# A change to a kernel

A Trainium2 kernel in Tile for eight cores. Each change is traced through the code before it is run; then its result is given, and at the end why.

## The inputs

From the reference program:

~~~python
D_MODEL = 1024
BATCH = 1
SEQ = 1024
DEPTH = 1
HEAD_DIM = 64
N_Q_HEADS = 8
N_KV_HEADS = 2
Q_PER_KV = N_Q_HEADS // N_KV_HEADS
ATTN_WIDTH = N_Q_HEADS * HEAD_DIM
KV_WIDTH = N_KV_HEADS * HEAD_DIM
WINDOW = 128
BLOCK = 128
N_BUCKETS = 32
MAX_DISTANCE = 128
CONV_WIDTH = D_MODEL - ATTN_WIDTH
CONV_GROUPS = 8
CONV_K = 3
IN_PROJ_WIDTH = ATTN_WIDTH + 2 * KV_WIDTH + 3 * CONV_WIDTH
D_FF = -(-8 * D_MODEL // (3 * 256)) * 256
N_MOD = 6
EPS = 1e-6
NEG_INF = -1e30
kernel_name = "hymba_swa_sink_shortconv_adaln_block"
_drawn_inputs = setup_float32
def setup_float32(seed: int = 0) -> dict:
    key = jax.random.key(0)
    ks = jax.random.split(key, 20)
    f32 = jnp.float32
    n = lambda k, shape, scale: (jax.random.normal(k, shape, f32) * scale)
    return {
        "x": n(ks[0], (BATCH, SEQ, D_MODEL), 1.0),
        "c": n(ks[1], (BATCH, D_MODEL), 1.0),
        "rel_bias": n(ks[2], (N_BUCKETS, N_Q_HEADS), 0.5),
        "w_ada": n(ks[3], (DEPTH, D_MODEL, N_MOD * D_MODEL), D_MODEL ** -0.5),
        "b_ada": n(ks[4], (DEPTH, N_MOD * D_MODEL), 0.01),
        "g_norm1": 1.0 + n(ks[5], (DEPTH, D_MODEL), 0.02),
        "w_in": n(ks[6], (DEPTH, D_MODEL, IN_PROJ_WIDTH), D_MODEL ** -0.5),
        "sinks": n(ks[7], (DEPTH, N_Q_HEADS), 1.0),
        "conv_w": n(ks[8], (DEPTH, CONV_K, CONV_WIDTH), CONV_K ** -0.5),
        "g_attn_out": 1.0 + n(ks[9], (DEPTH, ATTN_WIDTH), 0.02),
        "g_conv_out": 1.0 + n(ks[10], (DEPTH, CONV_WIDTH), 0.02),
        "w_out": n(ks[11], (DEPTH, D_MODEL, D_MODEL), D_MODEL ** -0.5),
        "g_norm2": 1.0 + n(ks[12], (DEPTH, D_MODEL), 0.02),
        "w_gu": n(ks[13], (DEPTH, D_MODEL, 2 * D_FF), D_MODEL ** -0.5),
        "w_down": n(ks[14], (DEPTH, D_FF, D_MODEL), D_FF ** -0.5),
        "g_final": 1.0 + n(ks[15], (D_MODEL,), 0.02),
    }
def setup_float32(seed=0):
    import zlib
    import numpy as np
    out = dict(_drawn_inputs(seed))
    spreads = {}
    factors = {'b_ada': 3.245,
     'g_norm1': 3.761,
     'sinks': 29.827,
     'g_attn_out': 69.672,
     'g_conv_out': 68.246,
     'g_norm2': 14.32,
     'g_final': 21.585}
    for name, (base, spread) in spreads.items():
        noise = np.random.default_rng([zlib.crc32(name.encode()), seed]).standard_normal(out[name].shape)
        drawn = base * np.exp(spread * noise) if base else spread * noise
        out[name] = __import__('jax').numpy.asarray(drawn.astype(out[name].dtype))
    for name, factor in factors.items():
        out[name] = (out[name] * factor).astype(out[name].dtype)
    return out
def setup_inputs():
    return {k: jnp.asarray(v).astype(jnp.bfloat16) for k, v in setup_float32(0).items()}
~~~

## The kernel

This version passes the check below.

~~~python
import numpy as np
import ml_dtypes
import concourse.bass as bass
from concourse import mybir
AF = mybir.ActivationFunctionType
ALU = mybir.AluOpType
AX = mybir.AxisListType
BF = mybir.dt.bfloat16
F32 = mybir.dt.float32
ALL8 = ("core_a", "core_b", "hbm")
HP = (0, 2, 1, 3)
GROUPS = [list(range(8))]
NEG = -1e30
EPS = 1e-6
F32R = mybir.dt.float32r
def input_shard_spec():
    return {
        "c": (None, ALL8),
        "w_ada": (None, ALL8, None),
        "w_down": (None, ALL8, None),
    }
def _bucket(d):
    import math
    if d < 16:
        return d
    v = 16 + int(np.float32(np.log(np.float32(d) / np.float32(16))) / np.float32(math.log(128 / 16)) * np.float32(16))
    return min(v, 31)
def _consts():
    bf = ml_dtypes.bfloat16
    ident = np.eye(128, dtype=np.float32)
    p = np.arange(128)
    bd = (p[:, None] // 8 == p[None, :] // 8).astype(np.float32)
    oh = np.zeros((33, 383), np.float32)
    for i in range(383):
        d = 255 - i
        if 0 <= d < 128:
            oh[_bucket(d), i] = 1.0
        else:
            oh[32, i] = NEG
    flags = np.zeros((8, 2), np.float32)
    for r in range(8):
        first = (r >> 1) == 0
        flags[r] = (NEG, 0.0) if first else (0.0, 1.0)
    ohp = np.zeros((128, 384), np.float32)
    ohp[0:33, 0:383] = oh
    cb = np.concatenate([ident, bd, ohp], axis=1).astype(bf)
    return cb, flags
def kernel(tc, ins, outs):
    nc = tc.nc
    out = outs[0]
    cb_np, flags_np = _consts()
    cb_d = nc.inline_tensor(cb_np, name="k_consts")
    fl_d = nc.inline_tensor(flags_np, name="k_flags")
    ext_d = nc.dram_tensor("ext_bias", [128, 4 * 383], BF)
    from contextlib import ExitStack
    with ExitStack() as es:
        pool = es.enter_context(tc.sbuf_pool(name="main", bufs=1))
        work = es.enter_context(tc.sbuf_pool(name="work", bufs=2))
        mm = es.enter_context(tc.psum_pool(name="mm", bufs=4))
        big = es.enter_context(tc.psum_pool(name="big", bufs=2))
        def mmt(shape, dt=F32, nm="mm"):
            return mm.tile(shape, dt, name=nm, tag="mm")
        def bgt(shape, dt=F32, nm="bg"):
            return big.tile(shape, dt, name=nm, tag="big")
        pid = nc.sync.partition_id()
        g = pid % 2
        t = pid // 2
        T = lambda shape, dt, nm: pool.tile(shape, dt, name=nm)
        nc.scalar.preload_act_table_set("natural_log_exp_and_others")
        c_t = T([128, 1], BF, "c_t")
        wa = T([128, 6144], BF, "wa")
        wada = ins["w_ada"][0]
        nc.scalar.dma_start(out=c_t[:], in_=ins["c"][:, :].rearrange("o (p f) -> (o p) f", f=1))
        nc.sync.dma_start(out=wa[:, 0:1024], in_=wada[:, 0:1024])
        nc.scalar.dma_start(out=wa[:, 1024:2048], in_=wada[:, 1024:2048])
        xin = T([128, 3, 1024], BF, "xin")
        x = ins["x"][0]
        halo = (t * 2 + 7) % 8
        nc.sync.dma_start(out=xin[:, 1:3, :], in_=x[bass.ds(t * 256, 256), :].rearrange("(b p) f -> p b f", p=128))
        nc.sync.dma_start(out=xin[:, 0, :], in_=x[bass.ds(halo * 128, 128), :])
        win = ins["w_in"][0].rearrange("(k p) f -> p k f", p=128)
        wq = T([128, 8, 256], BF, "wq")
        nc.sync.dma_start(out=wq[:], in_=win[:, :, bass.ds(g * 256, 256)])
        wkk = T([128, 8, 2, 64], BF, "wkk")
        nc.sync.dma_start(out=wkk[:, :, 0], in_=win[:, :, bass.ds(g * 64 + 512, 64)])
        wv = T([128, 8, 64], BF, "wv")
        nc.sync.dma_start(out=wv[:], in_=win[:, :, bass.ds(g * 64 + 640, 64)])
        wcv = T([128, 3, 8, 256], BF, "wcv")
        for s in (2, 1, 0):
            nc.sync.dma_start(out=wcv[:, s], in_=win[:, :, bass.ds(g * 256 + 768 + 512 * s, 256)])
        nc.sync.dma_start(out=wa[:, 2048:6144], in_=wada[:, 2048:6144])
        xo = T([128, 1024], BF, "xo")
        nc.sync.dma_start(out=xo[:], in_=x.rearrange("(b r) f -> b r f", r=128)[:, bass.ds(pid * 16, 16), :])
        wo = T([128, 8, 1024], BF, "wo")
        nc.sync.dma_start(out=wo[:], in_=ins["w_out"][0].rearrange("(k p) f -> p k f", p=128))
        wg = T([128, 8, 352], BF, "wg")
        wu = T([128, 8, 352], BF, "wu")
        wgu = ins["w_gu"][0].rearrange("(k p) f -> p k f", p=128)
        nc.sync.dma_start(out=wg[:], in_=wgu[:, :, bass.ds(pid * 352, 352)])
        nc.sync.dma_start(out=wu[:], in_=wgu[:, :, bass.ds(pid * 352 + 2816, 352)])
        wd = T([128, 3, 1024], BF, "wd")
        nc.sync.dma_start(out=wd[:, 0:2, :], in_=ins["w_down"][0][0:256, :].rearrange("(k p) f -> p k f", p=128))
        nc.sync.dma_start(out=wd[0:96, 2, :], in_=ins["w_down"][0][256:352, :])
        cb = T([128, 640], BF, "cb")
        nc.gpsimd.dma_start(out=cb[:], in_=cb_d[:, :])
        ident = cb[:, 0:128]
        oh = cb[0:33, 256:639]
        pidp = nc.gpsimd.partition_id()
        gp_ = pidp % 2
        rb = T([33, 4], BF, "rb")
        nc.vector.memset(rb[:], 1.0)
        sv = T([128, 128], BF, "sv")
        nc.vector.memset(sv[:], 0.0)
        nc.gpsimd.dma_start(out=rb[0:32, :], in_=ins["rel_bias"][:, bass.ds(gp_ * 4, 4)])
        nc.gpsimd.dma_start(out=sv[0:48, :], in_=ins["b_ada"][0].rearrange("(r p) -> r p", p=128))
        nc.gpsimd.dma_start(out=sv[48:56, :], in_=ins["g_norm1"][0].rearrange("(r p) -> r p", p=128))
        sk = T([128, 4], BF, "sk")
        fl = T([128, 2], F32, "fl")
        nc.gpsimd.dma_start(out=fl[:], in_=fl_d[bass.ds(pidp, 1), :].broadcast_to([128, 2]))
        nc.gpsimd.dma_start(out=sk[:], in_=ins["sinks"][:, bass.ds(gp_ * 4, 4)].broadcast_to([128, 4]))
        nc.gpsimd.dma_start(out=sv[72:78, :], in_=ins["conv_w"][0][:, bass.ds(gp_ * 256, 256)].rearrange("k (c p) -> k c p", p=128))
        for nm_, r0, n_ in (("g_norm2", 56, 8), ("g_attn_out", 64, 4), ("g_conv_out", 68, 4)):
            nc.scalar.dma_start(out=sv[r0:r0 + n_, :], in_=ins[nm_][0].rearrange("(r p) -> r p", p=128))
        nc.scalar.dma_start(out=sv[78:86, :], in_=ins["g_final"].rearrange("(r p) -> r p", p=128))
        mod_s = [T([128, 16], F32, "mod_s0"), T([128, 32], F32, "mod_s1")]
        mod_r = [T([128, 8, 16], F32, "mod_r0"), T([128, 8, 32], F32, "mod_r1")]
        m_s = [T([128, 8, 4, 16], BF, f"m_s{i}") for i in range(2)]
        m_r = [T([128, 8, 4, 16], BF, f"m_r{i}") for i in range(2)]
        h_s = [T([128, 8, 32], BF, f"h_s{i}") for i in range(4)]
        h_r = [T([128, 8, 8, 32], BF, f"h_r{i}") for i in range(4)]
        _ys = [T([128, 1024], BF, f"y_s{i}") for i in range(2)]
        y_s = [_ys[(b // 2) % 2] for b in range(8)]
        y_r = [T([128, 8, 128], BF, f"y_r{i}") for i in range(8)]
        _os = [T([128, 128], BF, f"o_s{i}") for i in range(2)]
        o_s = [_os[(b // 2) % 2] for b in range(8)]
        o_r = [T([128, 1024], BF, f"o_r{i}") for i in range(8)]
        shared = [z[:] for z in (*mod_r, *m_r, *h_r, *y_r, *o_r)]
        cc = es.enter_context(tc.collective(replica_groups=GROUPS, sems=24, shared_outs=shared))
        sems = list(cc.sems)
        def send(dst, src, **pat):
            s = sems.pop(0)
            inc = cc.remote_dma_broadcast_einops(dst, src, remote_sem=s, **pat)
            cc.wait_inc(s, inc, acquire=[dst])
        mhalf = T([128, 1], F32, "mhalf")
        nc.vector.memset(mhalf[:], -0.5)
        epst = T([128, 1], F32, "epst")
        nc.vector.memset(epst[:], EPS)
        def rstd(o, ss, tmp, scale):
            nc.scalar.activation(tmp, ss, AF.Ln, scale=scale, bias=epst[:, 0:1])
            nc.scalar.activation(o, tmp, AF.Exp, scale=-0.5)
        ones = T([128, 128], BF, "ones")
        nc.vector.memset(ones[:], 1.0)
        ce = T([128, 1], F32, "ce")
        cond = T([128, 1], BF, "cond")
        nc.scalar.activation(ce[:], c_t[:], AF.Exp, scale=-1.0)
        nc.vector.tensor_scalar(ce[:], ce[:], 1.0, None, op0=ALU.add)
        nc.vector.reciprocal(ce[:], ce[:])
        nc.vector.tensor_tensor(cond[:], c_t[:], ce[:], op=ALU.mult)
        def mod_part(i, lo, n):
            ps = mmt([128, n], nm=f"modps{i}")
            for m in range(n):
                nc.tensor.matmul(ps[:, m:m + 1], lhsT=wa[:, (lo + m) * 128:(lo + m + 1) * 128], rhs=cond[:], start=True, stop=True)
            nc.vector.tensor_copy(mod_s[i][:], ps[:])
            send(mod_r[i][:], mod_s[i][:], repeat="R p f -> S p R f")
        mod_part(0, 0, 16)
        ext = work.tile([128, 4, 383], BF, name="ext", tag="xn")
        rbb = T([33, 4, 128], BF, "rbb")
        nc.vector.tensor_copy(rbb[:], rb[:].unsqueeze(2).broadcast_to([33, 4, 128]))
        for h in range(4):
            extp = mmt([128, 383], nm="extp")
            nc.tensor.matmul(extp[:], lhsT=rbb[:, HP[h]], rhs=oh, start=True, stop=True)
            nc.vector.tensor_copy(ext[:, h], extp[:])
        nc.gpsimd.dma_start(out=ext_d[:, :], in_=ext[:].rearrange("p h i -> p (h i)"))
        bias = T([128, 4, 256], BF, "bias")
        bias0 = T([128, 4, 256], BF, "bias0")
        nc.gpsimd.dma_start(out=bias[:], in_=bass.AP(ext_d, 127, [[4 * 383 - 1, 128], [383, 4], [1, 256]]))
        svp = mmt([128, 128], BF, "svp")
        nc.tensor.transpose(svp[:], sv[:], ident)
        svt = T([128, 86], F32, "svt")
        nc.vector.tensor_copy(svt[:], svp[:, 0:86])
        sk32 = T([128, 4], F32, "sk32")
        nc.vector.tensor_copy(sk32[:].rearrange("p (b a) -> p b a", a=2), sk[:].rearrange("p (a b) -> p b a", b=2))
        mod = T([128, 48], F32, "mod")
        def mod_reduce(i, lo, n):
            nc.vector.tensor_reduce(mod[:, lo:lo + n], mod_r[i][:].rearrange("p r f -> p f r"), axis=AX.X, op=ALU.add)
            nc.vector.tensor_tensor(mod[:, lo:lo + n], mod[:, lo:lo + n], svt[:, lo:lo + n], op=ALU.add)
        identr = T([128, 128], F32R, "identr")
        nc.vector.tensor_copy(identr[:], ident)
        xss = T([128, 3], F32, "xss")
        xrs = T([128, 3], F32, "xrs")
        xrt = T([128, 3], F32, "xrt")
        h1 = T([128, 8, 384], BF, "h1")
        xT = {}
        for b in (1, 2, 0):
            xn = work.tile([128, 1024], F32R, name="xn", tag="xn")
            junk = xn
            if b == 2:
                nc.vector.scalar_tensor_tensor(junk[:], xin[:, b], 1.0, xin[:, b], op0=ALU.mult, op1=ALU.mult, accum_out=xss[:, b:b + 1])
            else:
                nc.scalar.activation(junk[:], xin[:, b], AF.Square, accum_out=xss[:, b:b + 1])
            rstd(xrs[:, b:b + 1], xss[:, b:b + 1], xrt[:, b:b + 1], 1.0 / 1024)
            nc.vector.tensor_scalar(xn[:], xin[:, b], xrs[:, b:b + 1], None, op0=ALU.mult)
            if b:
                pt = bgt([128, 8, 128], nm="xpt")
                xT[b] = [pt[:, k] for k in range(8)]
            else:
                pts = [mmt([128, 4, 128], nm=f"xpt{i}") for i in range(2)]
                xT[b] = [pts[k // 4][:, k % 4] for k in range(8)]
            for k in range(8):
                nc.tensor.matmul(xT[b][k], lhsT=xn[:, k * 128:(k + 1) * 128], rhs=identr[:], start=True, stop=True)
        mod_reduce(0, 0, 16)
        A1 = T([128, 8], F32, "A1")
        nc.vector.scalar_tensor_tensor(A1[:], mod[:, 8:16], 1.0, svt[:, 48:56], op0=ALU.add, op1=ALU.mult)
        def h1_evac(b, k):
            o = h1[:, k, b * 128:(b + 1) * 128]
            if (b + k) % 2:
                nc.scalar.activation(o, xT[b][k], AF.Identity, scale=A1[:, k:k + 1], bias=mod[:, k:k + 1])
            else:
                nc.vector.tensor_scalar(o, xT[b][k], A1[:, k:k + 1], mod[:, k:k + 1], op0=ALU.mult, op1=ALU.add)
        for k in range(8):
            for b in (1, 2):
                h1_evac(b, k)
        for k in range(8):
            h1_evac(0, k)
        nc.gpsimd.tensor_copy(wkk[:, :, 1], wkk[:, :, 0])
        qT = T([128, 2, 256], F32R, "qT")
        kT = T([128, 384], F32R, "kT")
        vv = T([128, 3, 64], BF, "vv")
        qp = mmt([128, 2, 256], nm="qp")
        for c in range(2):
            for k in range(8):
                nc.tensor.matmul(qp[:, c], lhsT=wq[:, k, c * 128:(c + 1) * 128], rhs=h1[:, k, 128:384], start=k == 0, stop=k == 7)
        nc.scalar.activation(qT[:], qp[:], AF.Copy, scale=0.125)
        kp = mmt([128, 384], nm="kp")
        for k in range(8):
            nc.tensor.matmul(kp[:], lhsT=wkk[:, k].rearrange("p a b -> p (a b)"), rhs=h1[:, k], start=k == 0, stop=k == 7)
        nc.scalar.activation(kT[:], kp[:], AF.Copy)
        vp = mmt([128, 3, 64], nm="vp")
        for b in range(3):
            for k in range(8):
                nc.tensor.matmul(vp[:, b], lhsT=h1[:, k, b * 128:(b + 1) * 128], rhs=wv[:, k], start=k == 0, stop=k == 7)
        nc.vector.tensor_copy(vv[:], vp[:])
        nc.vector.tensor_copy(bias0[:], bias[:])
        nc.vector.tensor_scalar(bias0[:, :, 0:128], bias[:, :, 0:128], fl[:, 0:1], None, op0=ALU.add)
        def scores(qb):
            bi = bias0 if qb == 0 else bias
            S = bgt([128, 4, 256], nm="S")
            for j in range(2):
                nc.tensor.matmul(S[:, 2 * j:2 * j + 2], lhsT=ident, rhs=bi[:, 2 * j:2 * j + 2], start=True, stop=False)
            for i in range(4):
                h = HP[i]
                po = 64 * (h % 2)
                nc.tensor.matmul(S[:, i], lhsT=qT[po:po + 64, h // 2, qb * 128:qb * 128 + 128],
                                 rhs=kT[po:po + 64, qb * 128:qb * 128 + 256], start=False, stop=i % 2 == 1)
            mx = work.tile([128, 4], F32, name="mx")
            nm = work.tile([128, 4], F32, name="nm")
            nc.vector.tensor_reduce(mx[:], S[:], axis=AX.X, op=ALU.max)
            nc.vector.tensor_tensor(mx[:], mx[:], sk32[:], op=ALU.max)
            nc.vector.tensor_scalar(nm[:], mx[:], -1.0, None, op0=ALU.mult)
            sm = work.tile([128, 4], F32, name="sm")
            es_ = work.tile([128, 4], F32, name="es_")
            P = work.tile([128, 4, 256], BF, name="P")
            for h in range(4):
                nc.scalar.activation(P[:, h], S[:, h], AF.Exp, bias=nm[:, h:h + 1], accum_out=sm[:, h:h + 1])
            nc.vector.tensor_tensor(es_[:], sk32[:], nm[:], op=ALU.add)
            nc.scalar.activation(es_[:], es_[:], AF.Exp)
            nc.vector.tensor_tensor(sm[:], sm[:], es_[:], op=ALU.add)
            nc.vector.reciprocal(sm[:], sm[:])
            for h in range(4):
                nc.vector.tensor_scalar(P[:, h], P[:, h], sm[:, h:h + 1], None, op0=ALU.mult)
            return P
        def attn_out(qb, P):
            ptp = mmt([128, 8, 128], BF, "ptp")
            for h in range(4):
                for j in range(2):
                    nc.tensor.transpose(ptp[:, h * 2 + j], P[:, h, j * 128:(j + 1) * 128], ident)
            PT = work.tile([128, 8, 128], BF, name="PT")
            nc.scalar.activation(PT[:], ptp[:], AF.Copy)
            op_ = mmt([128, 2, 128], nm="op_")
            for i in range(4):
                h = HP[i]
                po = 64 * (h % 2)
                for j in range(2):
                    nc.tensor.matmul(op_[po:po + 64, h // 2], lhsT=vv[:, qb + j], rhs=PT[:, i * 2 + j], start=j == 0, stop=j == 1)
            nc.vector.tensor_copy(m_s[qb][:, :, 0:2, :].rearrange("p s c a -> p c s a"),
                                  op_[:].rearrange("p c (s a) -> p c s a", a=16))
        def conv(qb):
            o0 = 128 * qb + 126
            for c in range(2):
                ps = []
                for s in (2, 1, 0):
                    pc = mmt([128, 130], nm=f"cv{s}")
                    for k in range(8):
                        nc.tensor.matmul(pc[:], lhsT=wcv[:, s, k, c * 128:(c + 1) * 128], rhs=h1[:, k, o0:o0 + 130], start=k == 0, stop=k == 7)
                    ps.append(pc)
                xc, gc, gb = ps
                xs = work.tile([128, 130], BF, name="xs")
                nc.scalar.activation(xs[:], xc[:], AF.Copy)
                u = work.tile([128, 130], BF, name="u")
                nc.vector.tensor_tensor(u[:], gc[:], xs[:], op=ALU.mult)
                if qb == 0:
                    nc.vector.tensor_scalar(u[:, 0:2], u[:, 0:2], fl[:, 1:2], None, op0=ALU.mult)
                w = lambda k: svt[:, 72 + 2 * k + c:73 + 2 * k + c]
                a0 = work.tile([128, 128], BF, name="a0")
                nc.vector.tensor_scalar(a0[:], u[:, 0:128], w(0), None, op0=ALU.mult)
                a1 = work.tile([128, 128], F32, name="a1")
                nc.vector.scalar_tensor_tensor(a1[:], u[:, 1:129], w(1), a0[:], op0=ALU.mult, op1=ALU.add)
                a2 = work.tile([128, 128], F32, name="a2")
                nc.vector.scalar_tensor_tensor(a2[:], u[:, 2:130], w(2), a1[:], op0=ALU.mult, op1=ALU.add)
                nc.vector.tensor_tensor(m_s[qb][:, :, 2 + c, :], gb[:, 2:130].rearrange("p (s a) -> p s a", a=16),
                                        a2[:].rearrange("p (s a) -> p s a", a=16), op=ALU.mult)
        PA = scores(0)
        PB = scores(1)
        conv(0)
        attn_out(0, PA)
        send(m_r[0][:].rearrange("p r c a -> p r (c a)"), m_s[0][:].rearrange("p s c a -> p s (c a)"), rearrange="R P S F -> S P R F")
        conv(1)
        attn_out(1, PB)
        send(m_r[1][:].rearrange("p r c a -> p r (c a)"), m_s[1][:].rearrange("p s c a -> p s (c a)"), rearrange="R P S F -> S P R F")
        mod_part(1, 16, 32)
        xot = T([128, 8, 128], BF, "xot")
        pt = mmt([128, 8, 128], BF, "xopt")
        for k in range(8):
            nc.tensor.transpose(pt[:, k], xo[:, k * 128:(k + 1) * 128], ident)
        nc.scalar.activation(xot[:], pt[:], AF.Copy)
        for k in range(8):
            if k % 2:
                nc.scalar.activation(wo[:, k], wo[:, k], AF.Copy, scale=svt[:, 64 + k:65 + k])
            else:
                nc.vector.tensor_scalar(wo[:, k], wo[:, k], svt[:, 64 + k:65 + k], None, op0=ALU.mult)
        mod_reduce(1, 16, 32)
        A2 = T([128, 8], F32, "A2")
        nc.vector.scalar_tensor_tensor(A2[:], mod[:, 32:40], 1.0, svt[:, 56:64], op0=ALU.add, op1=ALU.mult)
        G1 = mod[:, 16:24]
        SH2 = mod[:, 24:32]
        g2c = T([128, 16, 8], BF, "g2c")
        nc.vector.tensor_copy(g2c[:], mod[:, 40:48].unsqueeze(1).broadcast_to([128, 16, 8]))
        g2p = mmt([128, 128], nm="g2p")
        nc.tensor.matmul(g2p[:], lhsT=g2c[:].rearrange("p a q -> p (a q)"), rhs=ident, start=True, stop=True)
        G2 = T([128, 128], F32, "G2")
        nc.vector.tensor_copy(G2[:], g2p[:])
        gfc = T([128, 16, 8], BF, "gfc")
        nc.vector.tensor_copy(gfc[:], svt[:, 78:86].unsqueeze(1).broadcast_to([128, 16, 8]))
        gfp = mmt([128, 128], nm="gfp")
        nc.tensor.matmul(gfp[:], lhsT=gfc[:].rearrange("p a q -> p (a q)"), rhs=ident, start=True, stop=True)
        GF = T([128, 128], F32, "GF")
        nc.vector.tensor_copy(GF[:], gfp[:])
        bd32 = T([128, 128], F32, "bd32")
        nc.vector.tensor_copy(bd32[:], cb[:, 128:256])
        x1T = [T([128, 8, 64], BF, f"x1T{i}") for i in range(2)]
        x1o = T([128, 8, 128], F32, "x1o")
        def out_proj(ch):
            r = m_r[ch]
            sq = work.tile([128, 8, 4, 16], BF, name="sq")
            nc.vector.tensor_tensor(sq[:], r[:], r[:], op=ALU.mult)
            sv_ = sq[:].rearrange("p (t g) c a -> p t g c a", g=2)
            ssp = mmt([128, 2, 64], nm="ssp")
            for ty in range(2):
                n = 0
                for gg in range(2):
                    for c in range(2):
                        nc.tensor.matmul(ssp[:, ty], lhsT=ones[:], rhs=sv_[:, :, gg, ty * 2 + c, :], start=n == 0, stop=n == 3)
                        n += 1
            rr = work.tile([128, 2, 64], F32, name="rr")
            rrb = work.tile([128, 2, 64], BF, name="rrb")
            rstd(rrb[:], ssp[:], rr[:], 1.0 / 512)
            mT = work.tile([128, 2, 4, 4, 16], BF, name="mT")
            rv = r[:].rearrange("p (t g) c a -> p t g c a", g=2)
            for gg in range(2):
                for c in range(4):
                    nc.vector.tensor_tensor(mT[:, gg, c], rv[:, :, gg, c, :],
                                            rrb[:, c // 2].rearrange("p (t a) -> p t a", a=16), op=ALU.mult)
            for hf in range(2):
                yp = mmt([128, 4, 64], nm="yp")
                for f in range(4):
                    ft = hf * 4 + f
                    n = 0
                    for gg in range(2):
                        for c in range(4):
                            kidx = 2 * gg + c if c < 2 else 4 + 2 * gg + (c - 2)
                            nc.tensor.matmul(yp[:, f], lhsT=wo[:, kidx, ft * 128:(ft + 1) * 128],
                                             rhs=mT[:, gg, c].rearrange("p t a -> p (t a)"), start=n == 0, stop=n == 7)
                            n += 1
                tmp = work.tile([128, 4, 64], F32, name="tmp")
                nc.vector.tensor_tensor(tmp[:], yp[:], G1[:, hf * 4:hf * 4 + 4].unsqueeze(2).broadcast_to([128, 4, 64]), op=ALU.mult)
                xv = xot[:, hf * 4:hf * 4 + 4].rearrange("p k (t c a) -> p k t c a", c=2, a=16)
                nc.vector.tensor_tensor(x1T[ch][:, hf * 4:hf * 4 + 4].rearrange("p k (t a) -> p k t a", a=16),
                                        tmp[:].rearrange("p k (t a) -> p k t a", a=16), xv[:, :, :, ch, :], op=ALU.add)
            sq2 = work.tile([128, 8, 64], BF, name="sq2")
            nc.scalar.activation(sq2[:], x1T[ch][:], AF.Square)
            s2 = mmt([128, 64], nm="s2")
            for ft in range(8):
                nc.tensor.matmul(s2[:], lhsT=ones[:], rhs=sq2[:, ft], start=ft == 0, stop=ft == 7)
            r2 = work.tile([128, 64], F32, name="r2")
            r2b = work.tile([128, 64], BF, name="r2b")
            rstd(r2b[:], s2[:], r2[:], 1.0 / 1024)
            xr2 = work.tile([128, 8, 64], BF, name="xr2")
            nc.vector.tensor_tensor(xr2[:], x1T[ch][:], r2b[:].unsqueeze(1).broadcast_to([128, 8, 64]), op=ALU.mult)
            for pc in range(2):
                for ft in range(8):
                    nc.vector.tensor_scalar(h_s[ch * 2 + pc][:, ft], xr2[:, ft, pc * 32:pc * 32 + 32], A2[:, ft:ft + 1], SH2[:, ft:ft + 1],
                                            op0=ALU.mult, op1=ALU.add)
                send(h_r[ch * 2 + pc][:].rearrange("p r k a -> p r (k a)"), h_s[ch * 2 + pc][:].rearrange("p k a -> p (k a)"),
                     repeat="R p f -> S p R f")
            xp = mmt([128, 4, 128], BF, "xp")
            for tt in range(4):
                xa = work.tile([128, 16, 8], BF, name="xa")
                nc.vector.tensor_copy(xa[:], x1T[ch][:, :, tt * 16:(tt + 1) * 16].rearrange("p q a -> p a q"))
                nc.tensor.transpose(xp[:, tt], xa[:].rearrange("p a q -> p (a q)"), ident)
            nc.vector.tensor_copy(x1o[:].rearrange("p (t c) f -> p t c f", c=2)[:, :, ch, :], xp[:])
        out_proj(0)
        out_proj(1)
        nc.scalar.preload_act_table_set("silu_and_others")
        _hd = [T([128, 3, 2, 128], BF, f"hid{i}") for i in range(2)]
        hid = [_hd[i % 2] for i in range(4)]
        HM = (128, 128, 96)
        def gu(pc):
            for m in range(3):
                w = HM[m]
                gp = mmt([128, 8, 32], nm="gp")
                up = mmt([128, 8, 32], nm="up")
                for k in range(8):
                    nc.tensor.matmul(gp[0:w], lhsT=wg[:, k, m * 128:m * 128 + w], rhs=h_r[pc][:, :, k, :], start=k == 0, stop=k == 7)
                for k in range(8):
                    nc.tensor.matmul(up[0:w], lhsT=wu[:, k, m * 128:m * 128 + w], rhs=h_r[pc][:, :, k, :], start=k == 0, stop=k == 7)
                sl = work.tile([128, 8, 32], BF, name="sl")
                nc.scalar.activation(sl[0:w], gp[0:w], AF.Silu)
                nc.vector.tensor_tensor(hid[pc][0:w, m].rearrange("p t (r a) -> p r t a", a=16),
                                        up[0:w].rearrange("p r (t a) -> p r t a", a=16),
                                        sl[0:w].rearrange("p r (t a) -> p r t a", a=16), op=ALU.mult)
        def down(pc, tt, b):
            yp = bgt([128, 1024], nm="dp")
            for n in range(2):
                for m in range(3):
                    w = HM[m]
                    nc.tensor.matmul(yp[:, n * 512:(n + 1) * 512], lhsT=hid[pc][0:w, m, tt], rhs=wd[0:w, m, n * 512:(n + 1) * 512],
                                     start=m == 0, stop=m == 2)
            nc.scalar.activation(y_s[b][:, 0:512], yp[:, 0:512], AF.Copy)
            nc.vector.tensor_copy(y_s[b][:, 512:1024], yp[:, 512:1024])
            send(y_r[b][:], y_s[b][:], rearrange="R (S a) (q f) -> S (a q) R f", sizes={"S": 8, "q": 8})
        def final(b):
            r = y_r[b]
            t1 = work.tile([128, 4, 128], BF, name="t1")
            nc.vector.tensor_tensor(t1[:], r[:, 0:4], r[:, 4:8], op=ALU.add)
            t2 = work.tile([128, 2, 128], F32, name="t2")
            nc.vector.tensor_tensor(t2[:], t1[:, 0:2], t1[:, 2:4], op=ALU.add)
            t3 = work.tile([128, 128], F32, name="t3")
            nc.vector.tensor_tensor(t3[:], t2[:, 0], t2[:, 1], op=ALU.add)
            nc.vector.tensor_tensor(t3[:], t3[:], G2[:], op=ALU.mult)
            x2 = work.tile([128, 128], F32, name="x2")
            nc.vector.tensor_tensor(x2[:], t3[:], x1o[:, b], op=ALU.add)
            jk = work.tile([128, 128], F32, name="jk")
            ss = work.tile([128, 1], F32, name="ss")
            nc.vector.scalar_tensor_tensor(jk[:], x2[:], 1.0, x2[:], op0=ALU.mult, op1=ALU.mult, accum_out=ss[:])
            sp = mmt([128, 1], nm="sp")
            nc.tensor.matmul(sp[:], lhsT=bd32[:], rhs=ss[:], start=True, stop=True)
            rs = work.tile([128, 1], F32, name="rs")
            nc.vector.tensor_scalar(rs[:], sp[:], 1.0 / 1024, EPS, op0=ALU.mult, op1=ALU.add)
            nc.gpsimd.tensor_tensor(rs[:], rs[:], mhalf[:], op=ALU.pow)
            nc.vector.scalar_tensor_tensor(o_s[b][:], x2[:], rs[:, 0:1], GF[:], op0=ALU.mult, op1=ALU.mult)
            send(o_r[b][:], o_s[b][:], repeat="R (a q) f -> S (R a) (q f)", sizes={"q": 8})
            nc.sync.dma_start(out=out[0][b * 128:(b + 1) * 128, :], in_=o_r[b][:])
        order = [(ch * 2 + pc, tt, 2 * (2 * pc + tt) + ch) for ch in range(2) for pc in range(2) for tt in range(2)]
        gu(0)
        done = []
        for i in range(4):
            if i + 1 < 4:
                gu(i + 1)
            for (pc, tt, b) in order[2 * i:2 * i + 2]:
                down(pc, tt, b)
                done.append(b)
                if len(done) >= 3:
                    final(done[len(done) - 3])
        final(done[-2])
        final(done[-1])
~~~

## The check

Each version is built for the chip and then run in the instruction-level simulator with its race detector on. The run must end, and the outputs must be finite and agree with the reference within bounds. A version can fail by a data race, a semaphore race, a deadlock, NaN or inf, wrong values, a read of memory that it has not written, or a refusal by the build. The simulator fills memory that was never written with NaN and refuses most reads of bytes that still belong to an earlier tile. Tile gives a tile its slot at its first write; tiles of one tag take their slots in the order in which the code first writes them, while other ready work may be reordered; a deadlock over slots is found when the kernel is built.

## Change 1, to the kernel above

~~~diff
--- before.py
+++ after.py
@@ -43,7 +43,7 @@
         flags[r] = (NEG, 0.0) if first else (0.0, 1.0)
     ohp = np.zeros((128, 384), np.float32)
     ohp[0:33, 0:383] = oh
-    cb = np.concatenate([ident, bd, ohp], axis=1).astype(bf)
+    cb = np.concatenate([ident, bd, ident[::-1], ohp], axis=1).astype(bf)
     return cb, flags
 def kernel(tc, ins, outs):
     nc = tc.nc
@@ -51,7 +51,7 @@
     cb_np, flags_np = _consts()
     cb_d = nc.inline_tensor(cb_np, name="k_consts")
     fl_d = nc.inline_tensor(flags_np, name="k_flags")
-    ext_d = nc.dram_tensor("ext_bias", [128, 4 * 383], BF)
+    ext_d = nc.dram_tensor("ext_bias", [4, 383], BF)
     from contextlib import ExitStack
     with ExitStack() as es:
         pool = es.enter_context(tc.sbuf_pool(name="main", bufs=1))
@@ -79,39 +79,53 @@
         nc.sync.dma_start(out=xin[:, 1:3, :], in_=x[bass.ds(t * 256, 256), :].rearrange("(b p) f -> p b f", p=128))
         nc.sync.dma_start(out=xin[:, 0, :], in_=x[bass.ds(halo * 128, 128), :])
         win = ins["w_in"][0].rearrange("(k p) f -> p k f", p=128)
+        wgu = ins["w_gu"][0].rearrange("(k p) f -> p k f", p=128)
         wq = T([128, 8, 256], BF, "wq")
-        nc.sync.dma_start(out=wq[:], in_=win[:, :, bass.ds(g * 256, 256)])
         wkk = T([128, 8, 2, 64], BF, "wkk")
-        nc.sync.dma_start(out=wkk[:, :, 0], in_=win[:, :, bass.ds(g * 64 + 512, 64)])
         wv = T([128, 8, 64], BF, "wv")
-        nc.sync.dma_start(out=wv[:], in_=win[:, :, bass.ds(g * 64 + 640, 64)])
         wcv = T([128, 3, 8, 256], BF, "wcv")
-        for s in (2, 1, 0):
-            nc.sync.dma_start(out=wcv[:, s], in_=win[:, :, bass.ds(g * 256 + 768 + 512 * s, 256)])
-        nc.sync.dma_start(out=wa[:, 2048:6144], in_=wada[:, 2048:6144])
         xo = T([128, 1024], BF, "xo")
-        nc.sync.dma_start(out=xo[:], in_=x.rearrange("(b r) f -> b r f", r=128)[:, bass.ds(pid * 16, 16), :])
         wo = T([128, 8, 1024], BF, "wo")
-        nc.sync.dma_start(out=wo[:], in_=ins["w_out"][0].rearrange("(k p) f -> p k f", p=128))
         wg = T([128, 8, 352], BF, "wg")
         wu = T([128, 8, 352], BF, "wu")
-        wgu = ins["w_gu"][0].rearrange("(k p) f -> p k f", p=128)
-        nc.sync.dma_start(out=wg[:], in_=wgu[:, :, bass.ds(pid * 352, 352)])
-        nc.sync.dma_start(out=wu[:], in_=wgu[:, :, bass.ds(pid * 352 + 2816, 352)])
         wd = T([128, 3, 1024], BF, "wd")
-        nc.sync.dma_start(out=wd[:, 0:2, :], in_=ins["w_down"][0][0:256, :].rearrange("(k p) f -> p k f", p=128))
-        nc.sync.dma_start(out=wd[0:96, 2, :], in_=ins["w_down"][0][256:352, :])
-        cb = T([128, 640], BF, "cb")
+        def gate(tile_ap):
+            nc.gpsimd.memset(tile_ap, 0.0)
+        def load1():
+            gate(wq[0:1, 0, 0:1])
+            nc.sync.dma_start(out=wq[:], in_=win[:, :, bass.ds(g * 256, 256)])
+            nc.sync.dma_start(out=wkk[:, :, 0], in_=win[:, :, bass.ds(g * 64 + 512, 64)])
+            nc.sync.dma_start(out=wv[:], in_=win[:, :, bass.ds(g * 64 + 640, 64)])
+            for s in (2, 1, 0):
+                nc.sync.dma_start(out=wcv[:, s], in_=win[:, :, bass.ds(g * 256 + 768 + 512 * s, 256)])
+            nc.sync.dma_start(out=wa[:, 2048:6144], in_=wada[:, 2048:6144])
+            nc.sync.dma_start(out=xo[:], in_=x.rearrange("(b r) f -> b r f", r=128)[:, bass.ds(pid * 16, 16), :])
+        def load2():
+            gate(wo[0:1, 0, 0:1])
+            wov = ins["w_out"][0].rearrange("(k p) f -> p k f", p=128)
+            for i in range(2):
+                nc.sync.dma_start(out=wo[:, 4 * i:4 * i + 4], in_=wov[:, 4 * i:4 * i + 4])
+        def load3():
+            gate(wg[0:1, 0, 0:1])
+            nc.sync.dma_start(out=wg[:], in_=wgu[:, :, bass.ds(pid * 352, 352)])
+            nc.sync.dma_start(out=wu[:], in_=wgu[:, :, bass.ds(pid * 352 + 2816, 352)])
+        def load4():
+            gate(wd[0:1, 0, 0:1])
+            nc.sync.dma_start(out=wd[:, 0:2, :], in_=ins["w_down"][0][0:256, :].rearrange("(k p) f -> p k f", p=128))
+            nc.sync.dma_start(out=wd[0:96, 2, :], in_=ins["w_down"][0][256:352, :])
+        cb = T([128, 768], BF, "cb")
         nc.gpsimd.dma_start(out=cb[:], in_=cb_d[:, :])
+        rb0 = T([32, 4], BF, "rb0")
         ident = cb[:, 0:128]
-        oh = cb[0:33, 256:639]
+        rev = cb[:, 256:384]
+        oh = cb[0:33, 384:767]
         pidp = nc.gpsimd.partition_id()
         gp_ = pidp % 2
+        nc.gpsimd.dma_start(out=rb0[:], in_=ins["rel_bias"][:, bass.ds(gp_ * 4, 4)])
         rb = T([33, 4], BF, "rb")
         nc.vector.memset(rb[:], 1.0)
         sv = T([128, 128], BF, "sv")
         nc.vector.memset(sv[:], 0.0)
-        nc.gpsimd.dma_start(out=rb[0:32, :], in_=ins["rel_bias"][:, bass.ds(gp_ * 4, 4)])
         nc.gpsimd.dma_start(out=sv[0:48, :], in_=ins["b_ada"][0].rearrange("(r p) -> r p", p=128))
         nc.gpsimd.dma_start(out=sv[48:56, :], in_=ins["g_norm1"][0].rearrange("(r p) -> r p", p=128))
         sk = T([128, 4], BF, "sk")
@@ -128,12 +142,10 @@
         m_r = [T([128, 8, 4, 16], BF, f"m_r{i}") for i in range(2)]
         h_s = [T([128, 8, 32], BF, f"h_s{i}") for i in range(4)]
         h_r = [T([128, 8, 8, 32], BF, f"h_r{i}") for i in range(4)]
-        _ys = [T([128, 1024], BF, f"y_s{i}") for i in range(2)]
-        y_s = [_ys[(b // 2) % 2] for b in range(8)]
-        y_r = [T([128, 8, 128], BF, f"y_r{i}") for i in range(8)]
-        _os = [T([128, 128], BF, f"o_s{i}") for i in range(2)]
-        o_s = [_os[(b // 2) % 2] for b in range(8)]
-        o_r = [T([128, 1024], BF, f"o_r{i}") for i in range(8)]
+        y_s = [T([128, 2, 1024], BF, f"y_s{i}") for i in range(2)]
+        y_r = [T([128, 8, 2, 128], BF, f"y_r{i}") for i in range(3)] + [T([128, 8, 128], BF, f"y_r{i}") for i in (3, 4)]
+        o_s = [T([128, 2, 128], BF, f"o_s{i}") for i in range(2)]
+        o_r = [T([128, 2, 1024], BF, f"o_r{i}") for i in range(3)] + [T([128, 1024], BF, f"o_r{i}") for i in (3, 4)]
         shared = [z[:] for z in (*mod_r, *m_r, *h_r, *y_r, *o_r)]
         cc = es.enter_context(tc.collective(replica_groups=GROUPS, sems=24, shared_outs=shared))
         sems = list(cc.sems)
@@ -141,13 +153,22 @@
             s = sems.pop(0)
             inc = cc.remote_dma_broadcast_einops(dst, src, remote_sem=s, **pat)
             cc.wait_inc(s, inc, acquire=[dst])
-        mhalf = T([128, 1], F32, "mhalf")
+        mhalf = T([128, 2], F32, "mhalf")
         nc.vector.memset(mhalf[:], -0.5)
         epst = T([128, 1], F32, "epst")
         nc.vector.memset(epst[:], EPS)
         def rstd(o, ss, tmp, scale):
             nc.scalar.activation(tmp, ss, AF.Ln, scale=scale, bias=epst[:, 0:1])
             nc.scalar.activation(o, tmp, AF.Exp, scale=-0.5)
+        nc.vector.tensor_copy(rb[0:32].rearrange("p (b a) -> p b a", a=2), rb0[:].rearrange("p (a b) -> p b a", b=2))
+        extp = mmt([4, 383], nm="extp")
+        nc.tensor.matmul(extp[:], lhsT=rb[:], rhs=oh, start=True, stop=True)
+        ext = T([4, 383], BF, "ext")
+        nc.vector.tensor_copy(ext[:], extp[:])
+        nc.scalar.dma_start(out=ext_d[:, :], in_=ext[:])
+        bias = T([128, 4, 256], BF, "bias")
+        bias0 = T([128, 4, 256], BF, "bias0")
+        nc.scalar.dma_start(out=bias[:], in_=bass.AP(ext_d, 0, [[1, 128], [383, 4], [1, 256]]))
         ones = T([128, 128], BF, "ones")
         nc.vector.memset(ones[:], 1.0)
         ce = T([128, 1], F32, "ce")
@@ -163,17 +184,7 @@
             nc.vector.tensor_copy(mod_s[i][:], ps[:])
             send(mod_r[i][:], mod_s[i][:], repeat="R p f -> S p R f")
         mod_part(0, 0, 16)
-        ext = work.tile([128, 4, 383], BF, name="ext", tag="xn")
-        rbb = T([33, 4, 128], BF, "rbb")
-        nc.vector.tensor_copy(rbb[:], rb[:].unsqueeze(2).broadcast_to([33, 4, 128]))
-        for h in range(4):
-            extp = mmt([128, 383], nm="extp")
-            nc.tensor.matmul(extp[:], lhsT=rbb[:, HP[h]], rhs=oh, start=True, stop=True)
-            nc.vector.tensor_copy(ext[:, h], extp[:])
-        nc.gpsimd.dma_start(out=ext_d[:, :], in_=ext[:].rearrange("p h i -> p (h i)"))
-        bias = T([128, 4, 256], BF, "bias")
-        bias0 = T([128, 4, 256], BF, "bias0")
-        nc.gpsimd.dma_start(out=bias[:], in_=bass.AP(ext_d, 127, [[4 * 383 - 1, 128], [383, 4], [1, 256]]))
+        load1()
         svp = mmt([128, 128], BF, "svp")
         nc.tensor.transpose(svp[:], sv[:], ident)
         svt = T([128, 86], F32, "svt")
@@ -246,7 +257,7 @@
             bi = bias0 if qb == 0 else bias
             S = bgt([128, 4, 256], nm="S")
             for j in range(2):
-                nc.tensor.matmul(S[:, 2 * j:2 * j + 2], lhsT=ident, rhs=bi[:, 2 * j:2 * j + 2], start=True, stop=False)
+                nc.tensor.matmul(S[:, 2 * j:2 * j + 2], lhsT=rev, rhs=bi[:, 2 * j:2 * j + 2], start=True, stop=False)
             for i in range(4):
                 h = HP[i]
                 po = 64 * (h % 2)
@@ -259,7 +270,7 @@
             nc.vector.tensor_scalar(nm[:], mx[:], -1.0, None, op0=ALU.mult)
             sm = work.tile([128, 4], F32, name="sm")
             es_ = work.tile([128, 4], F32, name="es_")
-            P = work.tile([128, 4, 256], BF, name="P")
+            P = work.tile([128, 4, 256], BF, name="P", tag="P")
             for h in range(4):
                 nc.scalar.activation(P[:, h], S[:, h], AF.Exp, bias=nm[:, h:h + 1], accum_out=sm[:, h:h + 1])
             nc.vector.tensor_tensor(es_[:], sk32[:], nm[:], op=ALU.add)
@@ -274,7 +285,7 @@
             for h in range(4):
                 for j in range(2):
                     nc.tensor.transpose(ptp[:, h * 2 + j], P[:, h, j * 128:(j + 1) * 128], ident)
-            PT = work.tile([128, 8, 128], BF, name="PT")
+            PT = work.tile([128, 8, 128], BF, name="PT", tag="PT")
             nc.scalar.activation(PT[:], ptp[:], AF.Copy)
             op_ = mmt([128, 2, 128], nm="op_")
             for i in range(4):
@@ -311,13 +322,16 @@
                                         a2[:].rearrange("p (s a) -> p s a", a=16), op=ALU.mult)
         PA = scores(0)
         PB = scores(1)
+        mod_part(1, 16, 32)
+        load2()
         conv(0)
         attn_out(0, PA)
         send(m_r[0][:].rearrange("p r c a -> p r (c a)"), m_s[0][:].rearrange("p s c a -> p s (c a)"), rearrange="R P S F -> S P R F")
+        load3()
         conv(1)
         attn_out(1, PB)
         send(m_r[1][:].rearrange("p r c a -> p r (c a)"), m_s[1][:].rearrange("p s c a -> p s (c a)"), rearrange="R P S F -> S P R F")
-        mod_part(1, 16, 32)
+        load4()
         xot = T([128, 8, 128], BF, "xot")
         pt = mmt([128, 8, 128], BF, "xopt")
         for k in range(8):
@@ -381,12 +395,12 @@
                             nc.tensor.matmul(yp[:, f], lhsT=wo[:, kidx, ft * 128:(ft + 1) * 128],
                                              rhs=mT[:, gg, c].rearrange("p t a -> p (t a)"), start=n == 0, stop=n == 7)
                             n += 1
-                tmp = work.tile([128, 4, 64], F32, name="tmp")
+                tmp = work.tile([128, 4, 64], F32, name="tmp", tag="t3")
                 nc.vector.tensor_tensor(tmp[:], yp[:], G1[:, hf * 4:hf * 4 + 4].unsqueeze(2).broadcast_to([128, 4, 64]), op=ALU.mult)
                 xv = xot[:, hf * 4:hf * 4 + 4].rearrange("p k (t c a) -> p k t c a", c=2, a=16)
                 nc.vector.tensor_tensor(x1T[ch][:, hf * 4:hf * 4 + 4].rearrange("p k (t a) -> p k t a", a=16),
                                         tmp[:].rearrange("p k (t a) -> p k t a", a=16), xv[:, :, :, ch, :], op=ALU.add)
-            sq2 = work.tile([128, 8, 64], BF, name="sq2")
+            sq2 = work.tile([128, 8, 64], BF, name="sq2", tag="x2")
             nc.scalar.activation(sq2[:], x1T[ch][:], AF.Square)
             s2 = mmt([128, 64], nm="s2")
             for ft in range(8):
@@ -428,48 +442,68 @@
                 nc.vector.tensor_tensor(hid[pc][0:w, m].rearrange("p t (r a) -> p r t a", a=16),
                                         up[0:w].rearrange("p r (t a) -> p r t a", a=16),
                                         sl[0:w].rearrange("p r (t a) -> p r t a", a=16), op=ALU.mult)
-        def down(pc, tt, b):
+        def down(pc, tt):
             yp = bgt([128, 1024], nm="dp")
             for n in range(2):
                 for m in range(3):
                     w = HM[m]
                     nc.tensor.matmul(yp[:, n * 512:(n + 1) * 512], lhsT=hid[pc][0:w, m, tt], rhs=wd[0:w, m, n * 512:(n + 1) * 512],
                                      start=m == 0, stop=m == 2)
-            nc.scalar.activation(y_s[b][:, 0:512], yp[:, 0:512], AF.Copy)
-            nc.vector.tensor_copy(y_s[b][:, 512:1024], yp[:, 512:1024])
-            send(y_r[b][:], y_s[b][:], rearrange="R (S a) (q f) -> S (a q) R f", sizes={"S": 8, "q": 8})
-        def final(b):
-            r = y_r[b]
-            t1 = work.tile([128, 4, 128], BF, name="t1")
+            ys = y_s[pc % 2]
+            nc.scalar.activation(ys[:, tt, 0:512], yp[:, 0:512], AF.Copy)
+            nc.vector.tensor_copy(ys[:, tt, 512:1024], yp[:, 512:1024])
+        def blk(pc, tt):
+            return 2 * (2 * (pc % 2) + tt) + pc // 2
+        def final(r, bs, ri):
+            n = len(bs)
+            if n == 1:
+                r = r.unsqueeze(2)
+            t1 = work.tile([128, 4, n, 128], BF, name="t1", tag="P")
             nc.vector.tensor_tensor(t1[:], r[:, 0:4], r[:, 4:8], op=ALU.add)
-            t2 = work.tile([128, 2, 128], F32, name="t2")
+            t2 = work.tile([128, 2, n, 128], F32, name="t2", tag="PT")
             nc.vector.tensor_tensor(t2[:], t1[:, 0:2], t1[:, 2:4], op=ALU.add)
-            t3 = work.tile([128, 128], F32, name="t3")
+            t3 = work.tile([128, n, 128], F32, name="t3", tag="t3")
             nc.vector.tensor_tensor(t3[:], t2[:, 0], t2[:, 1], op=ALU.add)
-            nc.vector.tensor_tensor(t3[:], t3[:], G2[:], op=ALU.mult)
-            x2 = work.tile([128, 128], F32, name="x2")
-            nc.vector.tensor_tensor(x2[:], t3[:], x1o[:, b], op=ALU.add)
-            jk = work.tile([128, 128], F32, name="jk")
-            ss = work.tile([128, 1], F32, name="ss")
-            nc.vector.scalar_tensor_tensor(jk[:], x2[:], 1.0, x2[:], op0=ALU.mult, op1=ALU.mult, accum_out=ss[:])
-            sp = mmt([128, 1], nm="sp")
+            nc.vector.tensor_tensor(t3[:], t3[:], G2[:].unsqueeze(1).broadcast_to([128, n, 128]), op=ALU.mult)
+            x2 = work.tile([128, n, 128], F32, name="x2", tag="x2")
+            ss = work.tile([128, n], F32, name="ss", tag="ss")
+            for i, b in enumerate(bs):
+                nc.vector.tensor_tensor(x2[:, i], t3[:, i], x1o[:, b], op=ALU.add)
+                nc.vector.scalar_tensor_tensor(t3[:, i], x2[:, i], 1.0, x2[:, i], op0=ALU.mult, op1=ALU.mult, accum_out=ss[:, i:i + 1])
+            sp = mmt([128, n], nm="sp")
             nc.tensor.matmul(sp[:], lhsT=bd32[:], rhs=ss[:], start=True, stop=True)
-            rs = work.tile([128, 1], F32, name="rs")
+            rs = work.tile([128, n], F32, name="rs", tag="rs")
             nc.vector.tensor_scalar(rs[:], sp[:], 1.0 / 1024, EPS, op0=ALU.mult, op1=ALU.add)
-            nc.gpsimd.tensor_tensor(rs[:], rs[:], mhalf[:], op=ALU.pow)
-            nc.vector.scalar_tensor_tensor(o_s[b][:], x2[:], rs[:, 0:1], GF[:], op0=ALU.mult, op1=ALU.mult)
-            send(o_r[b][:], o_s[b][:], repeat="R (a q) f -> S (R a) (q f)", sizes={"q": 8})
-            nc.sync.dma_start(out=out[0][b * 128:(b + 1) * 128, :], in_=o_r[b][:])
-        order = [(ch * 2 + pc, tt, 2 * (2 * pc + tt) + ch) for ch in range(2) for pc in range(2) for tt in range(2)]
+            nc.gpsimd.tensor_tensor(rs[:], rs[:], mhalf[:, 0:n], op=ALU.pow)
+            os_ = o_s[ri % 2]
+            for i in range(n):
+                nc.vector.scalar_tensor_tensor(os_[:, i], x2[:, i], rs[:, i:i + 1], GF[:], op0=ALU.mult, op1=ALU.mult)
+            o = o_r[ri]
+            for i, b in enumerate(bs):
+                ov = o[:, i] if n == 2 else o[:]
+                send(ov, os_[:, i], repeat="R (a q) f -> S (R a) (q f)", sizes={"q": 8})
+                nc.sync.dma_start(out=out[0][b * 128:(b + 1) * 128, :], in_=ov)
+        def ypiece(pc):
+            for tt in range(2):
+                down(pc, tt)
+                ys = y_s[pc % 2]
+                dst = y_r[pc][:, :, tt] if pc < 3 else y_r[3 + tt][:]
+                send(dst, ys[:, tt], rearrange="R (S a) (q f) -> S (a q) R f", sizes={"S": 8, "q": 8})
+        def fin(pc):
+            if pc < 3:
+                final(y_r[pc][:], [blk(pc, 0), blk(pc, 1)], pc)
+            else:
+                final(y_r[3][:], [blk(3, 0)], 3)
+                final(y_r[4][:], [blk(3, 1)], 4)
         gu(0)
-        done = []
-        for i in range(4):
-            if i + 1 < 4:
-                gu(i + 1)
-            for (pc, tt, b) in order[2 * i:2 * i + 2]:
-                down(pc, tt, b)
-                done.append(b)
-                if len(done) >= 3:
-                    final(done[len(done) - 3])
-        final(done[-2])
-        final(done[-1])
+        gu(1)
+        ypiece(0)
+        gu(2)
+        fin(0)
+        ypiece(1)
+        gu(3)
+        fin(1)
+        ypiece(2)
+        ypiece(3)
+        fin(2)
+        fin(3)
~~~

### Trace

1. The hunks in order.
   - `cb` gains a 128-column `ident[::-1]`, so it is 768 wide.
   - `ext_d` becomes [4, 383].
   - The weight DMAs move into `load1` to `load4`, each behind a one-element gpsimd memset `gate`.
   - New views `rev` and `oh = cb[0:33, 384:767]`, and a new tile `rb0`.
   - `y_s`, `y_r`, `o_s`, `o_r` are regrouped; `mhalf` is [128, 2].
   - The bias table is built early with one matmul; its DMAs run on scalar.
   - `load1()` follows `mod_part(0)`.
   - `lhsT=rev` replaces `ident` in `scores`; tags "P" and "PT" are named.
   - `mod_part(1)` moves ahead of `conv(0)`; `load2` to `load4` are placed.
   - `tmp` and `sq2` take tags "t3" and "x2".
   - `down`, `final` and the closing schedule work per piece.

2. Constants. The columns are ident 0:128, bd 128:256, rev 256:384, ohp 384:768. `rev = cb[:, 256:384]` and `oh` at 384:767 (383 columns) match. `bd32` still copies `cb[:, 128:256]`. Closed.

3. Is the head order kept? The old code used `rbb[:, HP[h]]`, giving 0, 2, 1, 3. Now `rb[0:32]` viewed as (b a) takes `rb0` viewed as (a b). Destination 2b+a receives source 2a+b: 0←0, 1←2, 2←1, 3←3. Row 32 stays 1.0 from the memset and multiplies the NEG row of `oh`. `rb0` is filled by a DMA of rel_bias [32, 4]. The matmul has K=33, M=4, N=383 fp32, 1532 bytes, inside one bank. Every byte of `ext` is written by the copy.

4. Does the reversal restore the old bias? Old: offset 127 + p·1531 + 383h + j is row p, so ext[h, 127−p+j]. New: offset 0 + p + 383h + j is ext[h, p+j]. At p=127, j=255, h=3 the index is 382 + 1149 = 1531, the last of 1532 elements, so it is in bounds. With `lhsT=rev`, S[p] = Σk rev[k,p]·bias[k] = bias[127−p] = ext[h, 127−p+j]. These are equal. `bias0` adds a flag that does not vary by row to columns 0:128, so the flip leaves it unchanged. NEG times 0 is a finite 0, and −2e30 fits bf16.

5. The DRAM round trip. The write `ext_d[:, :]` and the read of `bass.AP(ext_d, 0, ...)` both sit on the scalar queue. The Trainium skill (DMA: Bandwidth & Descriptors) says two DMAs on one queue are not ordered, so a semaphore wait is needed. Both name the same tensor `ext_d`, and Tile records read-after-write through it and emits the completion wait. The source overlaps itself, which that page allows for a source. Closed by the tensor dependency.

6. Can the early bias chain hang the scalar queue? The ACT DMA waits for the DVE copy, which waits for the PE, then `rb`, then the `rb0` and `cb` DMAs on gpsimd. None of those waits for ACT. Closed.

7. The gates. `gate(wq[0:1, 0, 0:1])` writes one bf16 element in SBUF on gpsimd, which is legal there. The following DMA covers that element, so it is a WAW that Tile orders. If the order were lost, a zero would land in a weight; the shared bytes prevent this. `wo[:, 0:4]`, `wg` and `wd[:, 0:2]` each cover their gated element. `wu`, `wkk`, `wv`, `wcv` and `xo` are written whole where read: `wkk[:, :, 1]` is still copied from `[:, :, 0]` after `load1`. `wd[96:128, 2]` stays unwritten, but `wd[0:w, m]` with w=96 never reads it.

8. First reads against loads. `mod_part(0, 0, 16)` reads wa columns 0:2048, loaded at the top. `mod_part(1, 16, 32)` reads 2048:6144, loaded in `load1` before it. `wq` is read after `load1`; `wo` at the scaling loop after `load2`; `wg` in `gu(0)` after `load3`; `wd` in `down` after `load4`. All are traced before use.

9. Semaphores. Sends: mod 2, m 2, h 4, y 4·2 = 8, o 2+2+2+1+1 = 8. The total is 24, matching `sems=24`. Each send pops its own, so no two transfers share one. Every core runs the same pop order, with mod 1 now ahead of m 0 on all eight.

10. Receive buffers. `y_r[pc][:, :, tt]` is [128, 8, 128], R stepping 256 elements with 128 contiguous. The two tt slices are disjoint. The pattern gives a=16, q=8, R=8, f=128, which fits. Does `final` read before the second arrival? It reads `y_r[pc][:]`, overlapping both acquired slices, so it follows both `wait_inc` calls. For pc=3 the destinations are `y_r[3]` and `y_r[4]`, matching `fin(3)`. No receive bytes are reused. `o[:, 0]` is read by the output DMA while `o[:, 1]` arrives: disjoint bytes.

11. Source reuse. `y_s[0]` is used by pieces 0 and 2, `y_s[1]` by 1 and 3. Slice tt is rewritten two pieces later, and the local read by the earlier send orders that write. `o_s` goes ri 0,1,2,3,4 → 0,1,0,1,0; the send's source read orders each rewrite likewise.

12. The schedule. `hid[0]`: gu(0), down(0), gu(2), down(2). `hid[1]`: gu(1), down(1), gu(3), down(3). No hidden piece is overwritten before its down pass in code order. `blk` for pc 0..3: (0,2), (4,6), (1,3), (5,7), all eight blocks. The old formula 2·(2·pc+tt)+ch gives the same.

13. `final` with n=2. t1 is [128,4,2,128], matching `r[:, 0:4]`. t2 is [128,2,2,128]. G2 broadcasts over n. For each i, x2[:, i] is computed before t3[:, i] becomes the junk output, and t3[:, 1] is untouched in trip 0. `ss` is fp32, both columns written before the bd32 matmul; `sp` is [128, n]. The gpsimd pow reads `rs` and `mhalf[:, 0:n]`, both SBUF. n=1 uses `unsqueeze(2)` and `o[:]`, consistent.

14. Tags and space. P/t1 are 2048 bytes each, PT/t2 2048, tmp/t3 1024, sq2/x2 1024, two slots each. PA and PB are the two live P tiles, both last read in `attn_out`, long before t1. In `out_proj`, tmp and sq2 die inside the call. y_s grows 4096 bytes, o_s 512, cb 256, ext 766; rbb (1024) and about 7 KiB of separate final tiles go. Receive totals stay 16384 for each family. The total falls.

15. PSUM slots. Moving `mod_part(1)` places one mm tile between the scores and conv tiles. It needs only wa and cond and is evacuated at once by the DVE copy, so conv's three live tiles of four slots see no cycle. `S` and `dp` use "big" as before.

16. Weighing. No fault was found. The riskiest new accesses are the strided remote destination `y_r[pc][:, :, tt]`, closed by disjoint slices with separate semaphores and both acquires, and the `ext_d` round trip, closed by the tracked tensor. The residual risk is the collective helper's handling of a sliced destination, whose code is not printed. The forecast is a pass.

Verdict before the run: it passes the check (chance of passing: 86 in 100).

### Result

The version passed the check.

## Why change 1 passed

A near version was refused by the build:

~~~text
ValueError: Not enough space for pool "work" with 45.75 kb per partition, max_allocated=0 in MemoryType.SB. There was 40.03125 kb per partition left
Pool allocated at kernel.py:68
~~~

From that version to this one:

~~~diff
--- before.py
+++ after.py
@@ -271,5 +271,5 @@
             sm = work.tile([128, 4], F32, name="sm")
             es_ = work.tile([128, 4], F32, name="es_")
-            P = work.tile([128, 4, 256], BF, name="P")
+            P = work.tile([128, 4, 256], BF, name="P", tag="P")
             for h in range(4):
                 nc.scalar.activation(P[:, h], S[:, h], AF.Exp, bias=nm[:, h:h + 1], accum_out=sm[:, h:h + 1])
@@ -286,5 +286,5 @@
                 for j in range(2):
                     nc.tensor.transpose(ptp[:, h * 2 + j], P[:, h, j * 128:(j + 1) * 128], ident)
-            PT = work.tile([128, 8, 128], BF, name="PT")
+            PT = work.tile([128, 8, 128], BF, name="PT", tag="PT")
             nc.scalar.activation(PT[:], ptp[:], AF.Copy)
             op_ = mmt([128, 2, 128], nm="op_")
@@ -396,10 +396,10 @@
                                              rhs=mT[:, gg, c].rearrange("p t a -> p (t a)"), start=n == 0, stop=n == 7)
                             n += 1
-                tmp = work.tile([128, 4, 64], F32, name="tmp")
+                tmp = work.tile([128, 4, 64], F32, name="tmp", tag="t3")
                 nc.vector.tensor_tensor(tmp[:], yp[:], G1[:, hf * 4:hf * 4 + 4].unsqueeze(2).broadcast_to([128, 4, 64]), op=ALU.mult)
                 xv = xot[:, hf * 4:hf * 4 + 4].rearrange("p k (t c a) -> p k t c a", c=2, a=16)
                 nc.vector.tensor_tensor(x1T[ch][:, hf * 4:hf * 4 + 4].rearrange("p k (t a) -> p k t a", a=16),
                                         tmp[:].rearrange("p k (t a) -> p k t a", a=16), xv[:, :, :, ch, :], op=ALU.add)
-            sq2 = work.tile([128, 8, 64], BF, name="sq2")
+            sq2 = work.tile([128, 8, 64], BF, name="sq2", tag="x2")
             nc.scalar.activation(sq2[:], x1T[ch][:], AF.Square)
             s2 = mmt([128, 64], nm="s2")
@@ -459,7 +459,7 @@
             if n == 1:
                 r = r.unsqueeze(2)
-            t1 = work.tile([128, 4, n, 128], BF, name="t1", tag="t1")
+            t1 = work.tile([128, 4, n, 128], BF, name="t1", tag="P")
             nc.vector.tensor_tensor(t1[:], r[:, 0:4], r[:, 4:8], op=ALU.add)
-            t2 = work.tile([128, 2, n, 128], F32, name="t2", tag="t2")
+            t2 = work.tile([128, 2, n, 128], F32, name="t2", tag="PT")
             nc.vector.tensor_tensor(t2[:], t1[:, 0:2], t1[:, 2:4], op=ALU.add)
             t3 = work.tile([128, n, 128], F32, name="t3", tag="t3")
~~~

The place most likely to break was the SBUF budget of pool `work`, `bufs=2`. The rule comes from the tile notes and the message: tiles of one tag share `bufs` slots sized to the largest, and the pool must fit in what is left.

In the near version t1 (2048 bytes), t2 (2048), `tmp` (1024) and `sq2` (1024) had slots apart from P, PT, t3 and x2. Summing all its work tags, with each tile rounded up to a multiple of 32 bytes, gives 23424 bytes, twice that is 46848, the message's 45.75 kb. Only 40.03125 kb was left, 5.71875 too little.

The lines `tag="P"`, `tag="PT"`, `tag="t3"` and `tag="x2"` merge four pairs of equal size: 6144 bytes, 12288 over two slots. The pool becomes 34560 bytes, 33.75 kb, and fits with 6.28125 kb spare.

The sharing also holds in time. P and PT are last read in `attn_out`, and `tmp` and `sq2` inside `out_proj`. All of that stands before the first `final`, so the later first writes wait for releases that depend on nothing in `final`. The version passed in the simulator; no run of this kernel on a chip is shown.

The trace in hindsight. The forecast was right. Step 14 decided it: it names the four shared pairs with their right sizes and closes the lifetimes of P, `tmp` and `sq2`. Its "The total falls" holds on recount: main grows by about 4640 bytes (4096 + 512 + 256 + 768 + 32 for `rb0` − 1024), while work falls from 41728 to 34560, that is by 7168, so the net fall is about 2528 bytes. The step left out `rb0` and formed no total against the limit. Step 16 ranks the strided receive slices and the `ext_d` round trip as riskiest, not the space. Its doubt over the unprinted collective helper is settled for the simulator by the pass.

To carry over. When a change doubles staging or final tiles in a two-slot pool, sum its tags at their largest tile times `bufs`, and check that any tag shared to save room joins tiles whose last reads come before the later first writes.
